# A change to a kernel

A Trainium2 kernel in Tile. Each change is traced through the code before it is run; then its result is given, and at the end why.

## The inputs

From the reference program:

~~~python
D_MODEL = 1024
BATCH = 1
SEQ = 512
DEPTH = 1
N_HEADS = 8
HEAD_DIM = 64
ATTN_WIDTH = N_HEADS * HEAD_DIM
MOBA_BLOCK = 256
MOBA_TOPK = 3
Q_BLOCK = 128
POOL_WINDOWS = (2, 4, 8, 16)
N_POOL_GROUPS = 4
POOL_WIDTH = D_MODEL // 2
POOL_GROUP = POOL_WIDTH // N_POOL_GROUPS
N_BUCKETS = 32
MAX_DISTANCE = 128
D_FF = 2816
CONV_WIDTH = 3
N_BRANCHES = 2
ALPHA = (2.0 * DEPTH) ** 0.25
BETA = (8.0 * DEPTH) ** -0.25
LN_EPS = 1e-5
IN_COLS = 3 * ATTN_WIDTH + POOL_WIDTH + N_BRANCHES * D_MODEL
NEG = -1e30
kernel_name = "hybrid_moba_pool_gated_deepnorm"
_drawn_inputs = setup_inputs
def setup_inputs(seed: int = 0) -> dict:
    key = jax.random.key(seed)
    ks = jax.random.split(key, 20)
    f32 = jnp.float32
    nrm = lambda k, shape, s: jax.random.normal(k, shape, f32) * s
    x = jax.random.normal(ks[0], (BATCH, SEQ, D_MODEL), f32)
    w_in = nrm(ks[1], (DEPTH, D_MODEL, IN_COLS), D_MODEL ** -0.5)
    col_scale = jnp.ones((IN_COLS,), f32).at[2 * ATTN_WIDTH:3 * ATTN_WIDTH].set(BETA)
    w_in = w_in * col_scale
    rel_bias = nrm(ks[2], (N_HEADS, N_BUCKETS), 0.5)
    w_pool_group = nrm(ks[3], (DEPTH, N_POOL_GROUPS, POOL_GROUP, POOL_GROUP), POOL_GROUP ** -0.5)
    pool_scale = 1.0 + nrm(ks[4], (DEPTH, POOL_WIDTH), 0.02)
    w_branch_attn = nrm(ks[5], (DEPTH, ATTN_WIDTH, D_MODEL), ATTN_WIDTH ** -0.5 * BETA)
    w_branch_pool = nrm(ks[6], (DEPTH, POOL_WIDTH, D_MODEL), POOL_WIDTH ** -0.5 * BETA)
    w_out = nrm(ks[7], (DEPTH, D_MODEL, D_MODEL), D_MODEL ** -0.5 * BETA)
    ln1_g = 1.0 + nrm(ks[8], (DEPTH, D_MODEL), 0.02)
    ln1_b = nrm(ks[9], (DEPTH, D_MODEL), 0.02)
    w_ffn_in = nrm(ks[10], (DEPTH, D_MODEL, 2 * D_FF), D_MODEL ** -0.5)
    conv_w = nrm(ks[11], (DEPTH, CONV_WIDTH, D_FF), CONV_WIDTH ** -0.5)
    conv_b = nrm(ks[12], (DEPTH, D_FF), 0.01)
    w_ffn_out = nrm(ks[13], (DEPTH, D_FF, D_MODEL), D_FF ** -0.5 * BETA)
    ln2_g = 1.0 + nrm(ks[14], (DEPTH, D_MODEL), 0.02)
    ln2_b = nrm(ks[15], (DEPTH, D_MODEL), 0.02)
    return {"x": x, "w_in": w_in, "rel_bias": rel_bias, "w_pool_group": w_pool_group,
            "pool_scale": pool_scale, "w_branch_attn": w_branch_attn, "w_branch_pool": w_branch_pool,
            "w_out": w_out, "ln1_g": ln1_g, "ln1_b": ln1_b, "w_ffn_in": w_ffn_in,
            "conv_w": conv_w, "conv_b": conv_b, "w_ffn_out": w_ffn_out,
            "ln2_g": ln2_g, "ln2_b": ln2_b}
def setup_inputs(seed=0):
    import zlib
    import numpy as np
    out = dict(_drawn_inputs(seed))
    spreads = {}
    factors = {'rel_bias': 8.0,
     'pool_scale': 25.232,
     'w_branch_attn': 3.195,
     'ln1_g': 2.857,
     'ln1_b': 2.706,
     'conv_b': 22.808,
     'ln2_g': 8.253,
     'ln2_b': 8.231}
    for name, (base, spread) in spreads.items():
        noise = np.random.default_rng([zlib.crc32(name.encode()), seed]).standard_normal(out[name].shape)
        drawn = base * np.exp(spread * noise) if base else spread * noise
        out[name] = __import__('jax').numpy.asarray(drawn.astype(out[name].dtype))
    for name, factor in factors.items():
        out[name] = (out[name] * factor).astype(out[name].dtype)
    return out
~~~

## The kernel

This version passes the check below.

~~~python
import math
from contextlib import ExitStack
import concourse.bass as bass
import concourse.tile as tile
from concourse import mybir
from concourse._compat import with_exitstack
F32 = mybir.dt.float32
F32R = mybir.dt.float32r
AF = mybir.ActivationFunctionType
ALU = mybir.AluOpType
PSUM = bass.MemoryType.PSUM
P = 128
S = 512
D = 1024
KT = D // P
NT = S // P
H = 8
DH = 64
DFF = 2816
NF = DFF // P
POOL_WINDOWS = (2, 4, 8, 16)
N_BUCKETS = 32
MAX_DISTANCE = 128
ALPHA = 2.0 ** 0.25
EPS = 1e-5
NEG = -1e30
STRIP = 640
PAD = 16
LEAD = 3
RING = 5
TMP = 4
PLAIN = (3, 2)
WARM = 7
KH = NF // 2
TAIL = 8
GSEVEN = 4
SEVEN = tuple(range(4, 18))
AHEAD = {"A": 4, "X": 5, "D": 6}
PRODUCTS = ("T3", "B11", "B21", "T1", "T2", "B22", "T4")
@with_exitstack
def layer_kernel(ctx: ExitStack, tc: tile.TileContext, xT, x, w_v, w_c, rel_bias, invcnt, w_group,
                 pscale, w_br, w_out, lnr, w_fi, convp, w_fo, out):
    nc = tc.nc
    const = ctx.enter_context(tc.tile_pool(name="const", bufs=1))
    wp = ctx.enter_context(tc.tile_pool(name="wp", bufs=1))
    edge = ctx.enter_context(tc.tile_pool(name="edge", bufs=1, side="right"))
    edge.tile([P, 8], F32, name="edge_t")
    actp = ExitStack()
    act = actp.enter_context(tc.tile_pool(name="act", bufs=1, side="right"))
    ps = ctx.enter_context(tc.tile_pool(name="ps", bufs=8, space=PSUM))
    dram = ctx.enter_context(tc.tile_pool(name="dram", bufs=1, space=bass.MemoryType.DRAM))
    def bank(name):
        return ps.tile([P, S], F32, tag="ps", name=name)
    def flip(v):
        (pst, pn), (_, n) = v.ap
        return bass.AP(tensor=v.tensor, offset=v.offset + P - 1, ap=[[pst, pn], [P, n // P], [-1, P]])
    def split(hi, lo, src, copy=None):
        if copy:
            copy(hi, src)
        else:
            nc.scalar.activation(hi, src, AF.Copy)
        state["lo"] = nc.vector.tensor_tensor(lo, src, hi.bitcast(F32), op=ALU.subtract)
        return state["lo"]
    pairs = S // P
    first = {"q": 0, "k": 4, "p": 8, "g": 12}
    chunks = [w_v[c] for c in range(4)]
    at = {}
    pair_of = {}
    def add(key, *tiles):
        at[key] = len(chunks)
        chunks.extend(tiles)
    def add_seven(key, *two):
        pair_of[key] = two
        for q in "AXDY":
            add((*key, q), (key, q))
    for j in PLAIN:
        add(("p", j), w_c[first["p"] + j])
    add_seven(("i", 0), w_c[first["p"]], w_c[first["p"] + 1])
    for p in range(pairs):
        add_seven(("i", 1 + p), w_c[first["q"] + p], w_c[first["k"] + p])
    fill = [("g", 8 * g + f) for f in range(GSEVEN) for g in range(2)]
    for n, j in fill:
        add((n, j), w_c[first[n] + j])
    for f in range(KT - 1):
        add(("br", f), w_br[f])
    for f in range(GSEVEN, KT):
        add_seven(("g", f), w_c[first["g"] + f], w_c[first["g"] + KT + f])
    add(("br", KT - 1), w_br[KT - 1])
    WO0 = len(chunks)
    chunks += [w_out[k * P:(k + 1) * P, :] for k in range(KT)]
    FI0 = len(chunks)
    for f in range(NF):
        if f in SEVEN:
            add_seven(("f", f), w_fi[2 * f], w_fi[2 * f + 1])
        else:
            add(("f", f, "a"), w_fi[2 * f])
            add(("f", f, "u"), w_fi[2 * f + 1])
    FO0 = len(chunks)
    chunks += [(p, c) for p in PRODUCTS for c in range((KH + 1) // 2)]
    ready = {}
    state = {"next": 0, "limit": WO0 - 1}
    def fetch(pool=None, early=None):
        i = state["next"]
        state["next"] = i + 1
        for q, ahead in AHEAD.items():
            while coming[q]:
                key = coming[q][0]
                n, f = key
                if not homes.get((n, q)) or at[n, f, q] > i + (ahead if q != "A" or (n, f - 1) in pair_of else 0):
                    break
                fetch_raw(coming[q].pop(0), q)
        if isinstance(chunks[i], tuple):
            ready[i] = (fetch_fo if i >= FO0 else fetch_seven)(i, *chunks[i])
            return
        raw = wp.tile([P, D], F32, tag="wraw", name=f"wraw{i}", bufs=3)
        if pool is None:
            hi = wp.tile([P, D], F32R, tag="whi", name=f"whi{i}", bufs=RING)
            lo = wp.tile([P, D], F32R, tag="wlo", name=f"wlo{i}", bufs=RING)
        else:
            hi = pool.tile([P, D], F32R, name=f"whi{i}")
            lo = pool.tile([P, D], F32R, name=f"wlo{i}")
        parts = 2 if early else 1
        for c in range(parts):
            sl = slice(c * (D // parts), (c + 1) * (D // parts))
            (nc.scalar if early else nc.sync).dma_start(raw[:, sl], chunks[i][:, sl])
            split(hi[:, sl], lo[:, sl], raw[:, sl], fast if early and c == 0 else None)
            if c == 0 and early:
                early()
        ready[i] = (hi, lo)
    raws = {}
    pending = []
    coming = {q: list(pair_of) for q in "DAX"}
    def araw(f):
        return wp.tile([P, D], F32, tag="wraw", name=f"araw{f}", bufs=3)
    homes = {(n, "A"): araw for n in "igf"}
    def fetch_raw(key, q):
        a, u = pair_of[key]
        r = raws[key, q] = homes[key[0], q](key[1])
        if q == "A":
            nc.sync.dma_start(r, a)
        elif q == "D":
            nc.sync.dma_start(r, u[:, S:])
        else:
            v = r.rearrange("p (a c) -> p a c", a=2)
            (pst, pn), (est, _) = u.ap
            nc.sync.dma_start(v, bass.AP(tensor=u.tensor, offset=u.offset, ap=[[pst, pn], [0, 2], [est, S]]))
            state["acc"] = nc.gpsimd.dma_start(
                v, bass.AP(tensor=a.tensor, offset=a.offset, ap=[[pst, pn], [u.offset + S - a.offset, 2], [est, S]]),
                accum_op=ALU.add)
    def fetch_seven(i, key, q):
        n = S if q == "D" else D
        raw = raws[key, "A" if q == "Y" else q]
        if q == "Y":
            for c, o in ((slice(0, S), raws[key, "X"][:, S:]), (slice(S, D), raw[:, :S])):
                nc.vector.tensor_tensor(raw[:, c], o, raw[:, c], op=ALU.add)
        hi = wp.tile([P, D], F32R, tag="whi", name=f"whi{i}", bufs=RING)[:, :n]
        lo = wp.tile([P, D], F32R, tag="wlo", name=f"wlo{i}", bufs=RING)[:, :n]
        split(hi, lo, raw)
        return hi, lo
    def half(name, sl):
        return w_fo[int(name[1]) - 1, 2 - int(name[2])][:, sl]
    def piece(c):
        return slice(c * D, min((c + 1) * D, KH * S))
    def fetch_fo(i, name, c):
        sl = piece(c)
        n = sl.stop - sl.start
        step = {"T3": "=B11", "B11": "+B12", "T1": "+B22", "T2": "+B21", "T4": None}
        if name in step:
            raw = tw[:, sl]
        else:
            raw = wp.tile([P, D], F32, tag="wraw", name=f"wraw{i}", bufs=3)[:, :n]
            nc.sync.dma_start(raw, half(name, sl))
        hi = wp.tile([P, D], F32R, tag="whi", name=f"whi{i}", bufs=RING)[:, :n]
        lo = wp.tile([P, D], F32R, tag="wlo", name=f"wlo{i}", bufs=RING)[:, :n]
        split(hi, lo, raw)
        then = step.get(name)
        if then and then[0] == "+":
            nc.gpsimd.dma_start(raw, half(then[1:], sl), accum_op=ALU.add)
        elif then:
            nc.sync.dma_start(raw, half(then[1:], sl))
        return hi, lo
    def weights(i):
        while state["next"] <= min(i + LEAD, state["limit"]):
            fetch()
        return ready[i]
    def mm3(out_, w, a, start, stop, pin=False, **kw):
        (wh, wl), (ah, al) = w, a
        ins = nc.tensor.matmul(out_, wh, ah, start=start, stop=False, **kw)
        if pin:
            tc.keep_in_program_order(ins)
        nc.tensor.matmul(out_, wh, al, start=False, stop=False, **kw)
        nc.tensor.matmul(out_, wl, ah, start=False, stop=stop, **kw)
    def split3(v, a):
        return tuple(t.rearrange("p (a c) -> p a c", a=a) for t in v)
    t1, t2 = slice(0, 256), slice(256, 512)
    k1, k2 = slice(0, 4), slice(4, 8)
    parts = ("nT1", "T3", "nT2", "T4")
    def flush():
        if pending:
            pending.pop()()
    def t_form(n, tt, b11, b12, b21, b22):
        if n in ("nT1", "T3"):
            v, a = {"nT1": (b11, b11), "T3": (b12, b22)}[n]
            nc.vector.tensor_tensor(v, a, b12, op=ALU.subtract)
        else:
            v, a = {"nT2": (b22, b11), "T4": (b21, b22)}[n]
            nc.vector.scalar_tensor_tensor(v, a, -1.0, v, op0=ALU.mult, op1=ALU.subtract)
        split(*tt[n], v)
    def s_mm(key, q, part, act_, b, start, pin=False):
        wh, wl = split3(weights(at[(*key, q)]), 4 if q == "D" else KT)
        for k in range(4):
            mm3(b, (wh[:, 4 * part + k, :], wl[:, 4 * part + k, :]), (act_[0][:, k, :], act_[1][:, k, :]),
                start and k == 0, k == 3, pin and k == 0, skip_group_check=not start)
    def seven(key, whole, tt, y, u, done, between=None):
        ba, bb, bc = (bank(f"s{q}{key[0]}{key[1]}") for q in "abc")
        chain, low, c11 = ba[:, 256:], bb[:, :256], bc[:, :256]
        def b_(k, t):
            return whole[0][:, k, t], whole[1][:, k, t]
        s_mm(key, "A", 0, b_(k1, t1), chain, True)
        nc.scalar.activation(y, chain, AF.Copy)
        s_mm(key, "A", 1, b_(k2, t1), c11, True)
        flush()
        s_mm(key, "X", 0, tt["T3"], low, True)
        nc.scalar.activation(u[:, t2], low, AF.Copy)
        s_mm(key, "Y", 0, tt["nT2"], chain, False)
        nc.scalar.activation(u[:, t1], chain, AF.Copy)
        s_mm(key, "D", 0, tt["T4"], low, False)
        nc.vector.tensor_tensor(u[:, t1], u[:, t1], low, op=ALU.add)
        if between:
            between()
        s_mm(key, "X", 1, tt["nT1"], chain, False, between)
        nc.vector.tensor_tensor(u[:, t2], u[:, t2], chain, op=ALU.add)
        state["add"] = nc.vector.tensor_tensor(ba[:, t1], y, c11, op=ALU.add)
        def close():
            s_mm(key, "Y", 1, b_(k2, t2), chain, False, between)
            done(ba, u)
        pending.append(close)
    def fast(hi, src):
        for copy, c in ((nc.vector.tensor_copy, slice(0, 192)), (first_copy, slice(192, 512))):
            copy(hi[:, c], src[:, c])
    def first_copy(hi, src):
        nc.scalar.activation(hi, src, AF.Copy)
    xT_hi = act.tile([P, KT, S], F32R, tag="actT_hi", name="xT_hi")
    xT_lo = act.tile([P, KT, S], F32R, tag="actT_lo", name="xT_lo")
    keepp = ExitStack()
    zT = keepp.enter_context(tc.tile_pool(name="keepz", bufs=1)).tile([P, 4, S], F32, name="zT")
    attn = ExitStack()
    av = attn.enter_context(tc.tile_pool(name="av", bufs=3, side="right", reuse_waits="tile"))
    strips = {}
    wg_raw = av.tile([P, 4, P], F32, tag="strip", name="wg_raw")
    pooling = ExitStack()
    pb = pooling.enter_context(tc.tile_pool(name="pb", bufs=1, side="right", reuse_waits="tile"))
    phase = ExitStack()
    pw = phase.enter_context(tc.tile_pool(name="pw", bufs=1, reuse_waits="tile"))
    pw.tile([P, 16], F32, name="pw_gap")
    ti = {n: tuple(pw.tile([P, 4, 256], F32R, name=f"i{n}_{q}") for q in ("hi", "lo")) for n in parts}
    pw.tile([P, 48], F32, name="pw_gap2")
    xr = [pw.tile([P, 4, S], F32, name=f"xr{n}") for n in range(2)]
    eps_t = const.tile([P, 1], F32, name="eps_t")
    nc.gpsimd.memset(eps_t, EPS)
    dummy = const.tile([P, 1], F32, name="dummy")
    nc.scalar.activation(dummy, eps_t, AF.Copy)
    warm = const.tile([P, S], mybir.dt.bfloat16, name="warm")
    nc.vector.memset(warm, 0.0)
    wb_ = bank("warm_ps")
    for i in range(WARM):
        nc.tensor.matmul(wb_, warm[:, :P], warm, start=True, stop=True)
    def load_x(kt, xk, c=slice(0, S), copy=None):
        state["x"] = nc.sync.dma_start(xk[:, c], xT[kt * P:(kt + 1) * P, c])
        state["xlo"] = split(xT_hi[:, kt, c], xT_lo[:, kt, c], xk[:, c], copy)
    for kt in range(KT):
        xk = xr[kt // 4][:, kt % 4, :]
        if kt == 0:
            load_x(kt, xk, slice(0, 256), nc.vector.tensor_copy)
            fetch(early=lambda: load_x(kt, xk, slice(256, 512), nc.vector.tensor_copy))
        else:
            load_x(kt, xk)
            if kt % 2 == 0:
                fetch()
    behind = ExitStack()
    behind.enter_context(tc.issue_after(state["x"].ins))
    rel = const.tile([H, N_BUCKETS], F32, name="rel")
    nc.sync.dma_start(rel, rel_bias)
    cinv = const.tile([P, PAD], F32, name="cinv")
    nc.sync.dma_start(cinv, bass.AP(tensor=invcnt.tensor, offset=invcnt.offset, ap=[[0, P], [1, PAD]]))
    psc = const.tile([P, 4], F32, name="psc")
    nc.sync.dma_start(psc, pscale)
    cvp = const.tile([P, NF, 4], F32, name="cvp")
    nc.sync.dma_start(cvp, convp)
    ident = const.tile([P, P], F32, name="ident")
    nc.gpsimd.memset(ident, 1.0)
    nc.gpsimd.affine_select(ident, ident, pattern=[[-1, P]], base=0, channel_multiplier=1,
                            compare_op=ALU.is_equal, fill=0.0)
    nc.sync.dma_start(wg_raw, w_group)
    wg_hi, wg_lo = (pb.tile([P, 4, P], F32R, name=f"wg_{q}") for q in ("hi", "lo"))
    split(wg_hi, wg_lo, wg_raw)
    behind.close()
    F_d = dram.tile([H, STRIP], F32, name="F_d")
    def load_strip(h):
        strips[h] = av.tile([P, S], F32, tag="strip", name=f"strip{h}")
        nc.gpsimd.dma_start(strips[h], bass.AP(tensor=F_d.tensor, offset=F_d.offset + h * STRIP,
                                               ap=[[1, P], [1, S]]))
    def make_table():
        F_sb = av.tile([P, S], F32, tag="strip", name="F_sb")
        neg = av.tile([P, S], F32, tag="strip", name="neg")
        nc.gpsimd.memset(neg[:H, :STRIP - S], NEG)
        (pst, pn), _ = rel.ap
        runs, lo_ = _bucket_runs(), 0
        while runs:
            b, n = runs.pop(0)
            step = 0
            if n == 1:
                while runs and runs[0] == [b + n, 1]:
                    step, n = -1, n + 1
                    runs.pop(0)
            at_ = rel.offset + b - step * (n - 1)
            nc.vector.tensor_copy(F_sb[:H, S - lo_ - n:S - lo_],
                                  bass.AP(tensor=rel.tensor, offset=at_, ap=[[pst, pn], [step, n]]))
            lo_ += n
        return F_sb, neg
    def write_table(F_sb, neg):
        nc.gpsimd.dma_start(F_d[:, :S], F_sb[:H, :])
        nc.gpsimd.dma_start(F_d[:, S:], neg[:H, :STRIP - S])
    vv = av.tile([P, NT, H * DH], F32, name="vv", bufs=1)
    bs = [bank(f"v{j}") for j in range(NT)]
    for kt in range(KT):
        wh, wl = split3(weights(kt // 2), 2)
        wh, wl = wh[:, kt % 2, :], wl[:, kt % 2, :]
        xs_ = [(xT_hi[:, kt, j * P:(j + 1) * P], xT_lo[:, kt, j * P:(j + 1) * P]) for j in range(NT)]
        last = kt == KT - 1
        if last:
            for j in range(NT):
                mm3(bs[j], xs_[j], (wh, wl), False, True)
                nc.scalar.activation(vv[:, j, :], bs[j], AF.Copy)
        else:
            for n, (a, b) in enumerate(((0, 0), (1, 0), (0, 1))):
                for j in range(NT):
                    nc.tensor.matmul(bs[j], xs_[j][a], (wh, wl)[b], start=kt == 0 and n == 0, stop=False)
    gslot = {}
    dif = {}
    Q1 = {}
    K1 = {}
    KL = {}
    def head(h, *behind):
        p, e = divmod(h, 2)
        own, oth = slice(e * DH, (e + 1) * DH), slice((1 - e) * DH, (2 - e) * DH)
        qb, kb = raw_q[p], raw_k[p]
        Q1[h] = av.tile([P, S], F32R, tag="q1", name=f"q1_{h}")
        K1[h] = av.tile([P, S], F32R, tag="k1", name=f"k1_{h}")
        KL[h] = av.tile([P, S], F32R, tag="kl", name=f"kl_{h}")
        with ExitStack() as held:
            for ins in behind:
                held.enter_context(tc.issue_after(ins.ins))
            nc.scalar.activation(K1[h][own, :], kb[own, :], AF.Copy, scale=-1.0)
            nc.vector.scalar_tensor_tensor(KL[h][own, :], kb[own, :], -1.0, K1[h][own, :].bitcast(F32),
                                           op0=ALU.mult, op1=ALU.subtract)
            nc.scalar.activation(flip(Q1[h][own, :]), qb[own, :], AF.Copy, scale=DH ** -0.5)
            nc.vector.scalar_tensor_tensor(flip(Q1[h][oth, :]), qb[own, :], DH ** -0.5,
                                           flip(Q1[h][own, :]).bitcast(F32), op0=ALU.mult, op1=ALU.subtract)
        for t in (K1[h], KL[h]):
            nc.sync.dma_start(t[oth, :].bitcast(F32), t[own, :].bitcast(F32))
    sums = {}
    def pool_sum(j, b, sign=1.0, eng=None):
        eng = eng or nc.gpsimd
        w = POOL_WINDOWS[j]
        pt = pb.tile([P, PAD + S], F32, tag="tmp", name=f"pt{j}", bufs=TMP)
        nc.gpsimd.memset(pt[:, :PAD], 0.0)
        nc.scalar.activation(pt[:, PAD:], b, AF.Copy, scale=sign)
        cur, sh = pt, 1
        while sh < w:
            nxt = pb.tile([P, PAD + S], F32, tag="tmp", name=f"pw{j}_{sh}", bufs=TMP)
            o = 2 * sh - 1
            eng.tensor_tensor(nxt[:, o:], cur[:, o:], cur[:, o - sh:PAD + S - sh], op=ALU.add)
            cur, sh = nxt, 2 * sh
        sums[j] = pt, cur
    def pool_dif(j, *behind):
        w = POOL_WINDOWS[j]
        pt, cur = sums.pop(j)
        with ExitStack() as held:
            for ins in behind:
                held.enter_context(tc.issue_after(ins.ins))
            d = pb.tile([P, S], F32, tag="tmp", name=f"dif{j}", bufs=TMP)
            nc.vector.scalar_tensor_tensor(d, cur[:, PAD:], 1.0 / w, pt[:, PAD:], op0=ALU.mult, op1=ALU.subtract)
            nc.vector.tensor_tensor(d[:, :w - 1], cur[:, PAD:PAD + w - 1], cinv[:, :w - 1], op=ALU.mult)
            nc.vector.tensor_tensor(d[:, :w - 1], d[:, :w - 1], pt[:, PAD:PAD + w - 1], op=ALU.subtract)
            dd = pb.tile([P, 2, S], F32R, tag="dif", name=f"difs{j}", bufs=2)
            dif[j] = dd[:, 0, :], dd[:, 1, :]
            split(*dif[j], d)
    def pool_out(j):
        b = bank(f"zb{j}")
        mm3(b, (wg_hi[:, j, :], wg_lo[:, j, :]), dif[j], True, True)
        nc.scalar.activation(zT[:, j, :], b, AF.Copy, scale=psc[:, j:j + 1])
    def in_tile(kind, j):
        wh, wl = split3(weights(at[kind, j]), KT)
        b = bank(f"{kind}{j}")
        for kt in range(KT):
            mm3(b, (wh[:, kt, :], wl[:, kt, :]), (xT_hi[:, kt, :], xT_lo[:, kt, :]), kt == 0, kt == KT - 1)
        if kind == "p":
            pool_sum(j, b, eng=nc.vector if j == PLAIN[0] else None)
        else:
            gslot[j] = gates[:, len(gslot), :]
            nc.vector.tensor_copy(gslot[j], b)
    with tc.issue_after(state["xlo"].ins):
        t_form(parts[0], ti, xr[0][:, :, t1], xr[0][:, :, t2], xr[1][:, :, t1], xr[1][:, :, t2])
    for n in parts[1:]:
        t_form(n, ti, xr[0][:, :, t1], xr[0][:, :, t2], xr[1][:, :, t1], xr[1][:, :, t2])
    with tc.issue_after(state["lo"].ins):
        table = make_table()
    homes["i", "X"] = lambda n: xr[0][:, n % 2 * 2:n % 2 * 2 + 2, :].rearrange("p a c -> p (a c)")
    homes["i", "D"] = lambda n: xr[1][:, n % 2, :]
    raw_q = {}
    raw_k = {}
    in_tile("p", PLAIN[0])
    pool_dif(PLAIN[0])
    in_tile("p", PLAIN[1])
    def heads_done(p, ba):
        raw_q[p] = av.tile([P, S], F32, tag="rq", name=f"rq{p}")
        state["copy"] = nc.scalar.activation(raw_q[p], ba, AF.Copy)
    Ps = {}
    nms = {}
    exps = {}
    PTs = {}
    offs = [0, P, 3 * P, 6 * P]
    def scores(h):
        if h + 2 < H:
            load_strip(h + 2)
        pp = aw.tile([P, 10 * P], F32, tag="pp", name=f"pp{h}")
        nm = aw.tile([P, NT], F32, tag="nm", name=f"nm{h}")
        rs = aw.tile([P, NT], F32, tag="rs", name=f"rs{h}")
        b01 = bank(f"sc{h}_01")
        dst = [b01[:, :2 * P], b01[:, 2 * P:], bank(f"sc{h}_2")[:, :3 * P], bank(f"sc{h}_3")]
        for i in range(NT):
            n = max(2, i + 1) * P
            q = slice(i * P, (i + 1) * P)
            nc.tensor.matmul(dst[i], Q1[h][:, q], K1[h][:, :n], start=True, stop=False)
            nc.tensor.matmul(dst[i], Q1[h][:, q], KL[h][:, :n], start=False, stop=True)
        for i in range(NT):
            n = (i + 1) * P
            nc.vector.tensor_tensor_reduce(out=pp[:, offs[i]:offs[i] + n], in0=dst[i][:, :n],
                                           in1=strips[h][:, S - n:], scale=1.0, scalar=-3.0e38,
                                           op0=ALU.add, op1=ALU.max, accum_out=nm[:, i:i + 1])
        nms[h] = nc.vector.tensor_scalar(nm, nm, -1.0, None, op0=ALU.mult)
        for i in range(NT):
            n = (i + 1) * P
            exps[h] = nc.scalar.activation(pp[:, offs[i]:offs[i] + n], pp[:, offs[i]:offs[i] + n], AF.Exp,
                                           bias=nm[:, i:i + 1], accum_out=rs[:, i:i + 1])
        nc.vector.reciprocal(rs, rs)
        for i in range(NT):
            n = (i + 1) * P
            nc.gpsimd.tensor_scalar(pp[:, offs[i]:offs[i] + n], pp[:, offs[i]:offs[i] + n], rs[:, i:i + 1], 1.0,
                                    op0=ALU.mult, op1=ALU.mult)
        Ps[h] = pp
    for n in range(1 + pairs):
        if n == 0:
            u, done = xr[1][:, 3, :], lambda ba, u: pool_sum(0, ba)
        else:
            u = raw_k[n - 1] = av.tile([P, S], F32, tag="rk", name=f"rk{n - 1}")
            done = lambda ba, u, p=n - 1: heads_done(p, ba)
        seven(("i", n), (xT_hi, xT_lo), ti, xr[1][:, 2, n % 2 * 256:n % 2 * 256 + 256], u, done)
        if n == 0:
            pool_dif(PLAIN[1], state["add"])
            with tc.issue_after(state["acc"].ins):
                write_table(*table)
        elif n == 1:
            pool_dif(0, state["add"])
            pool_sum(1, xr[1][:, 3, :], -1.0)
            for j in PLAIN:
                pool_out(j)
        elif n == 2:
            pool_dif(1, state["add"])
            with tc.issue_after(state["acc"].ins):
                load_strip(0)
                load_strip(1)
            head(0, state["add"], state["copy"])
        elif n == 3:
            pool_out(0)
            pool_out(1)
            head(1, state["add"], state["copy"])
            pooling.close()
            aw = attn.enter_context(tc.tile_pool(name="aw", bufs=3, side="right", reuse_waits="tile"))
            scores(0)
    phase.close()
    keep = keepp.enter_context(tc.tile_pool(name="keep", bufs=1, reuse_waits="tile"))
    gates = keep.tile([P, 2 * GSEVEN, S], F32, name="gates")
    oT = keep.tile([P, 4, S], F32, name="oT")
    zT_hi = keep.tile([P, 4, S], F32R, name="zT_hi")
    zT_lo = keep.tile([P, 4, S], F32R, name="zT_lo")
    ap = attn.enter_context(tc.tile_pool(name="ap", bufs=2, reuse_waits="tile"))
    toff = {0: 0, 1: S, 3: S + 3 * P, 2: 2 * S}
    def trans(h):
        pp = Ps[h]
        PT = ap.tile([P, 10 * P], F32, tag="PT", name=f"PT{h}")
        bk = [bank(f"tr{h}_{n}") for n in range(3)]
        for kb in (0, 1, 3, 2):
            o = toff[kb]
            for i in range(kb, NT):
                c = o + (i - kb) * P
                nc.tensor.transpose(bk[c // S][:, c % S:c % S + P], pp[:, offs[i] + kb * P:offs[i] + (kb + 1) * P],
                                    ident)
        nc.scalar.activation(PT[:, :S], flip(bk[0]), AF.Copy)
        nc.vector.tensor_copy(PT[:, S:2 * S], flip(bk[1]))
        nc.vector.tensor_copy(PT[:, 2 * S:], flip(bk[2][:, :2 * P]))
        PTs[h] = PT
    def pv(p):
        b = bank(f"ob{p}")
        for kb in range(NT):
            n = (NT - kb) * P
            for e in range(2):
                h = 2 * p + e
                nc.tensor.matmul(b[e * DH:(e + 1) * DH, kb * P:], vv[:, kb, h * DH:(h + 1) * DH],
                                 PTs[h][:, toff[kb]:toff[kb] + n], start=kb == 0, stop=kb == NT - 1)
        state["o"] = nc.scalar.activation(oT[:, p, :], b, AF.Copy)
    scores(1)
    for h in range(H):
        if h + 2 < H:
            head(h + 2, nms[h], exps[h])
        if h < H - 1:
            in_tile(*fill.pop(0))
            flush()
        if h + 2 < H:
            scores(h + 2)
        trans(h)
        if h >= 4:
            with tc.issue_after(nms[h].ins), tc.issue_after(exps[h].ins):
                split(zT_hi[:, h - 4, :], zT_lo[:, h - 4, :], zT[:, h - 4, :])
        if h == H - 1:
            in_tile(*fill.pop(0))
        if h % 2:
            pv(h // 2)
    attn.close()
    bra = ExitStack()
    bp = bra.enter_context(tc.tile_pool(name="bp", bufs=1, reuse_waits="tile"))
    oT_hi = bp.tile([P, 4, S], F32R, name="oT_hi")
    oT_lo = bp.tile([P, 4, S], F32R, name="oT_lo")
    more = bp.tile([P, 4, S], F32, name="more")
    for k in range(4):
        split(oT_hi[:, k, :], oT_lo[:, k, :], oT[:, k, :])
    gxs = ExitStack()
    gx = gxs.enter_context(tc.tile_pool(name="gx", bufs=1, reuse_waits="tile"))
    gx.tile([P, 16], F32, name="gx_gap")
    tg = {"nT1": tuple(gx.tile([P, 4, 256], F32R, name=f"gnT1_{q}") for q in ("hi", "lo"))}
    gx.tile([P, 304], F32, name="gx_gap2")
    qraw = [gx.tile([P, D], F32, name=f"quad{n}") for n in range(4)]
    for n in parts[1:]:
        tg[n] = tuple(gx.tile([P, 4, 256], F32R, name=f"g{n}_{q}") for q in ("hi", "lo"))
    quads = [t.rearrange("p (k t) -> p k t", k=4) for t in qraw]
    for n, (k, t) in enumerate(((k1, t1), (k1, t2), (k2, t1), (k2, t2))):
        nc.gpsimd.dma_start(quads[n], xT[k.start * P:k.stop * P, t].rearrange("(k p) t -> p k t", p=P))
    state["limit"] = WO0 - 1
    branch = {}
    mts = {}
    def br_mm(f, br, b=None, ks=range(4), pin=False):
        wh, wl = split3(weights(at["br", f]), KT)
        b = b or bank(f"br{f}_{br}")
        for k in ks:
            src = (zT_hi[:, k, :], zT_lo[:, k, :]) if br else (oT_hi[:, k, :], oT_lo[:, k, :])
            mm3(b, (wh[:, 4 * br + k, :], wl[:, 4 * br + k, :]), src, k == 0, k == 3, pin and k == ks[0])
        return b
    def merged(f, a, b):
        nc.gpsimd.tensor_tensor(a, b, a, op=ALU.add)
        mts[f] = a
    unused = [more[:, n, :] for n in range(4)]
    forms = list(parts)
    for f in range(KT - 1):
        if f < GSEVEN:
            with tc.issue_after(state["o"].ins):
                for g in range(2):
                    nc.scalar.activation(gslot[8 * g + f], gslot[8 * g + f], AF.Sigmoid)
        for br in (1, 0):
            b = br_mm(f, br)
            if f < GSEVEN:
                t = gslot[8 * br + f]
                nc.vector.tensor_tensor(t, t, b, op=ALU.mult)
            else:
                t = branch[f, br] = unused.pop(0)
                nc.scalar.activation(t, b, AF.Copy)
        if f < GSEVEN:
            merged(f, gslot[f], gslot[8 + f])
            unused.append(gslot[8 + f])
        if f and forms:
            t_form(forms[0], tg, *quads)
            forms.pop(0)
            if not forms:
                homes["g", "X"] = lambda f: qraw[1 + 2 * (f % 2)]
                homes["g", "D"] = lambda f: qraw[2][:, f % 2 * S:(f % 2 + 1) * S]
    def gate_done(f, ba, u):
        if f < KT - 1:
            for br, v, scale in ((0, ba, 1.0), (1, u, -1.0)):
                nc.scalar.activation(v, v, AF.Sigmoid, scale=scale)
                nc.vector.tensor_tensor(branch[f, br], branch[f, br], v, op=ALU.mult)
            merged(f, branch[f, 0], branch[f, 1])
        else:
            for br, v, scale in ((0, ba, 1.0), (1, u, -1.0)):
                gslot[8 * br + f] = unused.pop(0)
                nc.scalar.activation(gslot[8 * br + f], v, AF.Sigmoid, scale=scale)
    last_bank = []
    def first_half():
        last_bank.append(br_mm(KT - 1, 1, None, range(2), True))
    for f in range(GSEVEN, KT):
        if f == KT - 1:
            state["limit"] = WO0 + RING - 1
        own = slice(f % 2 * 256, f % 2 * 256 + 256)
        seven(("g", f), (xT_hi, xT_lo), tg, zT[:, 0, own], qraw[0][:, f % 2 * S:(f % 2 + 1) * S],
              lambda ba, u, f=f: gate_done(f, ba, u), first_half if f == KT - 1 else None)
    bz = br_mm(f, 1, last_bank[0], range(2, 4), True)
    flush()
    gxs.close()
    ext = actp.enter_context(tc.tile_pool(name="ext", bufs=1, side="right"))
    mx_hi = act.tile([P, KT, S], F32R, tag="actT_hi", name="mx_hi")
    mx_lo = act.tile([P, KT, S], F32R, tag="actT_lo", name="mx_lo")
    for k in range(KT - 1):
        split(mx_hi[:, k, :], mx_lo[:, k, :], mts[k])
    for br, b in ((1, bz), (0, br_mm(f, 0, pin=True))):
        nc.vector.tensor_tensor(gslot[8 * br + f], gslot[8 * br + f], b, op=ALU.mult)
    merged(f, gslot[f], gslot[8 + f])
    split(mx_hi[:, f, :], mx_lo[:, f, :], mts[f])
    bra.close()
    keepp.close()
    hw = ctx.enter_context(tc.tile_pool(name="hw", bufs=1, reuse_waits="tile"))
    xs = hw.tile([P, NT, D], F32, name="xs")
    for i in range(NT):
        nc.gpsimd.dma_start(xs[:, i, :], x[i * P:(i + 1) * P, :])
    def ln_rows(r):
        t = hw.tile([P, 2, D], F32, tag="lnb", name=f"lnb{r}")
        nc.gpsimd.dma_start(t, bass.AP(tensor=lnr.tensor, offset=lnr.offset + r * D, ap=[[0, P], [D, 2], [1, D]]))
        nc.gpsimd.tensor_scalar(t[:, 0, :], t[:, 0, :], -0.5, None, op0=ALU.mult)
        return t
    lnb = ln_rows(0)
    ypool = ctx.enter_context(tc.tile_pool(name="ypool", bufs=1, reuse_waits="tile"))
    ytiles = [ypool.tile([P, S], F32, name=f"y{j}") for j in range(2)]
    hp = ExitStack()
    hTp = hp.enter_context(tc.tile_pool(name="hTp", bufs=1, reuse_waits="tile"))
    hT_hi = hTp.tile([P, KT, S], F32R, name="hT_hi")
    hT_lo = hTp.tile([P, KT, S], F32R, name="hT_lo")
    hr = ExitStack()
    hraw = hr.enter_context(tc.tile_pool(name="hr", bufs=1, reuse_waits="tile")).tile([P, KT, S], F32, name="hraw")
    st = const.tile([P, NT, 4, 6], F32, name="st")
    mv = const.tile([P, NT, 2], F32, name="mv")
    rstd = const.tile([P, NT, 2], F32, name="rstd")
    def add_residual(i, c0, c1, b):
        sl = xs[:, i, c0:c1]
        nc.vector.scalar_tensor_tensor(sl, sl, ALPHA, b, op0=ALU.mult, op1=ALU.add)
        for q in range(c0 // 256, c1 // 256):
            nc.vector.bn_stats(st[:, i, q, :], xs[:, i, q * 256:(q + 1) * 256])
    def moments(i):
        mu, var = mv[:, i, 0:1], mv[:, i, 1:2]
        nc.vector.bn_aggr(mv[:, i, :], st[:, i].rearrange("p a b -> p (a b)"))
        nc.scalar.activation(rstd[:, i, 0:1], var, AF.Sqrt, bias=eps_t)
        shifted = st[:, i, 0, 0:1]
        nc.vector.tensor_scalar(shifted, var, EPS, None, op0=ALU.add)
        return mu, shifted
    def invert(i, var, pin=lambda ins: ins):
        r, t = rstd[:, i, 0:1], rstd[:, i, 1:2]
        pin(nc.vector.reciprocal(r, r))
        pin(nc.vector.scalar_tensor_tensor(t, r, var, r, op0=ALU.mult, op1=ALU.mult))
        pin(nc.vector.scalar_tensor_tensor(t, t, 3.0, r, op0=ALU.subtract, op1=ALU.mult))
        return t
    def centre(i, c, mu):
        return nc.vector.scalar_tensor_tensor(xs[:, i, c], xs[:, i, c], mu, lnb[:, 0, c],
                                              op0=ALU.subtract, op1=ALU.mult)
    def rescale(i, c, r):
        return nc.vector.scalar_tensor_tensor(xs[:, i, c], xs[:, i, c], r, lnb[:, 1, c], op0=ALU.mult, op1=ALU.add)
    left, right, most, rest = (slice(a, b) for a, b in ((0, 512), (512, D), (512, 768), (768, D)))
    def scale_out(i):
        mu, var = moments(i)
        centre(i, slice(0, D), mu)
        r = invert(i, var)
        nc.scalar.activation(xs[:, i, :], xs[:, i, :], AF.Copy, scale=r)
        nc.gpsimd.dma_start(out[i * P:(i + 1) * P, :], xs[:, i, :], accum_op=ALU.add)
    def share_out(i):
        mu, var = moments(i)
        centre(i, slice(0, D), mu)
        r = invert(i, var)
        nc.scalar.activation(xs[:, i, right], xs[:, i, right], AF.Copy, scale=r)
        rescale(i, left, r)
        nc.gpsimd.tensor_tensor(xs[:, i, right], xs[:, i, right], lnb[:, 1, right], op=ALU.add)
    def finish(i):
        pin = tc.keep_in_program_order
        mu, var = moments(i)
        pin(centre(i, right, mu))
        r = invert(i, var, pin)
        nc.scalar.activation(xs[:, i, rest], xs[:, i, rest], AF.Copy, scale=r)
        pin(centre(i, left, mu))
        nc.gpsimd.tensor_tensor(xs[:, i, rest], xs[:, i, rest], lnb[:, 1, rest], op=ALU.add)
        pin(rescale(i, left, r))
        pin(rescale(i, most, r))
    def ln1_vec(i, wb):
        for n in range(2):
            add_residual(i, n * 512, (n + 1) * 512, wb[n])
        mu, var = moments(i)
        for c in (left, right):
            centre(i, c, mu)
        r = invert(i, var)
        for c in (left, right):
            rescale(i, c, r)
    def ln1_T(i):
        for n in range(2):
            b = bank(f"ht{i}_{n}")
            for k in range(4):
                kt = 4 * n + k
                nc.tensor.transpose(b[:, k * P:(k + 1) * P], xs[:, i, kt * P:(kt + 1) * P], ident)
            b = b.rearrange("p (a c) -> p a c", a=4)
            split(hT_hi[:, 4 * n:4 * n + 4, i * P:(i + 1) * P], hT_lo[:, 4 * n:4 * n + 4, i * P:(i + 1) * P], b)
            nc.scalar.activation(hraw[:, 4 * n:4 * n + 4, i * P:(i + 1) * P], b, AF.Copy)
    def wo_mm(wb, i, k):
        wh, wl = ready[WO0 + k]
        t = slice(i * P, (i + 1) * P)
        for n in range(2):
            c = slice(n * 512, (n + 1) * 512)
            mm3(wb[n], (mx_hi[:, k, t], mx_lo[:, k, t]), (wh[:, c], wl[:, c]), k == 0, k == KT - 1)
    wb = {i: [bank(f"wo{i}_{n}") for n in range(2)] for i in range(2)}
    for k in range(KT):
        while state["next"] < min(WO0 + KT, WO0 + k + 1 + LEAD):
            fetch(ext if state["next"] >= WO0 + RING else None)
        for i in range(2):
            wo_mm(wb[i], i, k)
    ln1_vec(0, wb[0])
    ln1_vec(1, wb[1])
    wb[2] = [bank(f"wo2_{n}") for n in range(2)]
    for k in range(KT):
        wo_mm(wb[2], 2, k)
    ln1_T(0)
    ln1_T(1)
    ln1_vec(2, wb[2])
    wb[3] = [bank(f"wo3_{n}") for n in range(2)]
    for k in range(KT):
        wo_mm(wb[3], 3, k)
        if k < RING:
            state["limit"] = FI0 + k
            fetch()
    ln1_vec(3, wb[3])
    def fi_mm(j, b, t):
        wh, wl = split3(weights(at["f", j // 2, "au"[j % 2]]), KT)
        for kt in range(KT):
            mm3(b[:, t], (wh[:, kt, :], wl[:, kt, :]), (hT_hi[:, kt, t], hT_lo[:, kt, t]), kt == 0, kt == KT - 1)
    def gated(j, a, u, sign=None):
        y = ytiles[j % 2]
        nc.scalar.activation(y, a, AF.Identity, bias=cvp[:, j, 3:4], scale=cvp[:, j, 2:3])
        nc.vector.scalar_tensor_tensor(y[:, 1:], a[:, :S - 1], cvp[:, j, 1:2], y[:, 1:], op0=ALU.mult, op1=ALU.add)
        nc.vector.scalar_tensor_tensor(y[:, 2:], a[:, :S - 2], cvp[:, j, 0:1], y[:, 2:], op0=ALU.mult, op1=ALU.add)
        nc.scalar.activation(y, y, AF.Gelu)
        if sign:
            nc.vector.scalar_tensor_tensor(fT[:, j, :], y, sign, u, op0=ALU.mult, op1=ALU.mult)
        else:
            nc.vector.tensor_tensor(fT[:, j, :], y, u, op=ALU.mult)
    def side(kh, c, t):
        return fT[:, kh * KH + c.start:kh * KH + c.stop, t]
    def side_split(n, c, src):
        split(sd[n][0][:, c, :], sd[n][1][:, c, :], src)
    def rd(c):
        return rb if c.start == 8 else ra[:, c, :]
    actp.close()
    fw = ctx.enter_context(tc.tile_pool(name="fw", bufs=1, side="right", reuse_waits="tile"))
    fT = fw.tile([P, NF, S], F32, name="fT")
    spp = ExitStack()
    sp = spp.enter_context(tc.tile_pool(name="sp", bufs=1, side="right", reuse_waits="tile"))
    tt = {n: tuple(sp.tile([P, 4, 256], F32R, name=f"{n}_{q}") for q in ("hi", "lo"))
          for n in ("nT1", "T3", "nT2", "T4")}
    sp.tile([P, 48], F32, name="sp_gap")
    NC = (KH + 1) // 2
    cuts = [slice(k, min(k + 4, KH)) for k in range(0, KH, 4)]
    hb = {}
    for j in range(RING):
        hb[j] = bank(f"fi{j}")
        fi_mm(j, hb[j], t1)
        if j == 0:
            ln1_T(2)
        elif j == RING - 2:
            ln1_T(3)
    for j in range(RING):
        state["limit"] = FI0 + RING + j
        fi_mm(j, hb[j], t2)
        if j % 2:
            gated(j // 2, hb[j - 1], hb[j])
    for n in parts:
        t_form(n, tt, *(hraw[:, k, t] for k in (k1, k2) for t in (t1, t2)))
    state["limit"] = len(chunks) - 1
    hr.close()
    xus = ExitStack()
    xu = xus.enter_context(tc.tile_pool(name="xu", bufs=1, reuse_waits="tile"))
    homes["f", "X"] = lambda f: xu.tile([P, D], F32, tag="xraw", name=f"xraw{f}", bufs=2)
    homes["f", "D"] = lambda f: xu.tile([P, S], F32, tag="draw", name=f"draw{f}", bufs=2)
    last = max(SEVEN)
    for f in range(RING // 2, last + 1):
        if f in SEVEN:
            y = xu.tile([P, 256], F32, tag="p1", name=f"p1f{f}", bufs=2)
            seven(("f", f), (hT_hi, hT_lo), tt, y, fT[:, f, :], lambda ba, u, f=f: gated(f, ba, u, -1.0))
            continue
        for j in range(max(RING, 2 * f), 2 * f + 2):
            hb[j] = bank(f"fi{j}")
            fi_mm(j, hb[j], slice(0, S))
            flush()
        gated(f, hb[2 * f], hb[2 * f + 1])
    spread = []
    for f in range(last + 1, NF):
        for j in range(2 * f, 2 * f + 2):
            hb[j] = bank(f"fi{j}")
            fi_mm(j, hb[j], slice(0, S))
            if pending:
                pending.pop()()
                xus.close()
                spp.close()
                sq = ctx.enter_context(tc.tile_pool(name="sq", bufs=1, side="right", reuse_waits="tile"))
                tw = sq.tile([P, KH * S], F32, name="tw")
                sd = [tuple(sq.tile([P, KH, 256], F32R, name=f"sd0_{q}") for q in ("hi", "lo"))]
                rb = sq.tile([P, 3, 256], F32, name="rb")
                ra = hw.tile([P, 8, 256], F32, tag="lnb", name="ra")
                pieces = list(range(NC))
                early = list(cuts)
            elif pieces:
                c = piece(pieces.pop(0))
                nc.sync.dma_start(tw[:, c], half("B22", c))
                nc.gpsimd.dma_start(tw[:, c], half("B12", c), accum_op=ALU.add)
        gated(f, hb[2 * f], hb[2 * f + 1])
        if early:
            c = early.pop(0)
            nc.vector.tensor_tensor(rd(c), side(0, c, t1), side(0, c, t2), op=ALU.subtract)
            side_split(0, c, rd(c))
            spread.append(c)
        for c in list(spread):
            if f >= KH + c.stop - 1 and (f > last + 1):
                spread.remove(c)
                nc.vector.tensor_tensor(side(0, c, t2), side(1, c, t2), side(0, c, t2), op=ALU.subtract)
                nc.vector.scalar_tensor_tensor(rd(c), side(1, c, t2), -1.0, rd(c),
                                               op0=ALU.mult, op1=ALU.subtract)
    assert not pieces and not early and not spread
    nc.scalar.activation(dummy, cvp[:, 0, :1], AF.Sqrt, bias=eps_t, scale=0.0)
    hp.close()
    fp = ctx.enter_context(tc.tile_pool(name="fp", bufs=1, reuse_waits="tile"))
    sd.append(tuple(fp.tile([P, KH, 256], F32R, name=f"sd1_{q}") for q in ("hi", "lo")))
    def prep_b22(c):
        nc.vector.scalar_tensor_tensor(rd(c), rd(c), -1.0, side(1, c, t1), op0=ALU.mult, op1=ALU.subtract)
        side_split(1, c, rd(c))
    prep = [lambda c: side_split(1, c, side(0, c, t1)),
            lambda c: side_split(0, c, side(1, c, t1)),
            lambda c: side_split(1, c, side(0, c, t2)),
            lambda c: side_split(0, c, rd(c)),
            prep_b22,
            lambda c: side_split(0, c, side(1, c, t2)),
            None]
    def operands(n, i, k):
        wh, wl = ready[FO0 + n * NC + k // 2]
        o = (k % 2) * S
        t = slice(i * P, (i + 1) * P)
        h, l = sd[n % 2]
        return (h[:, k, t], l[:, k, t]), wh[:, o:o + S], wl[:, o:o + S]
    def fo_mm(n, b, i, k, start, stop, c=slice(0, S), skip=False):
        a, wh, wl = operands(n, i, k)
        mm3(b, a, (wh[:, c], wl[:, c]), start, stop, skip_group_check=skip)
    def product(n, bs, start=True):
        for k in range(KH):
            if k % 2 == 0:
                weights(FO0 + n * NC + k // 2)
            if prep[n] and k % 4 == 1:
                prep[n](cuts[k // 4])
            for i in range(2):
                fo_mm(n, bs[i], i, k, start and k == 0, k == KH - 1, skip=not start)
    def gather(i, c0, c1, b, sign, first, last):
        sl = xs[:, i, c0:c1]
        if first:
            nc.vector.scalar_tensor_tensor(sl, sl, ALPHA, b, op0=ALU.mult,
                                           op1=ALU.add if sign > 0 else ALU.subtract)
        else:
            nc.vector.tensor_tensor(sl, sl, b, op=ALU.add if sign > 0 else ALU.subtract)
        if last:
            for q in range(c0 // 256, c1 // 256):
                nc.vector.bn_stats(st[:, i, q, :], xs[:, i, q * 256:(q + 1) * 256])
    def gather_all(bs, *parts):
        for i in range(2):
            for row, col, sign, first, last in parts:
                gather(2 * row + i, col * S, (col + 1) * S, bs[i], sign, first, last)
    def store(i):
        for eng, cs in ((nc.sync, left), (nc.scalar, right)):
            eng.dma_start(out[i * P:(i + 1) * P, cs], xs[:, i, cs])
    bank_a, bank_d, bank_e = ([bank(f"fo{q}{i}") for i in range(2)] for q in "ade")
    bank_b = [bank(f"fob{i}") for i in range(2)]
    product(0, bank_e)
    gather_all(bank_e, (1, 0, -1, True, False))
    gather(3, S, D, bank_e[1], 1, True, False)
    product(1, bank_a)
    gather_all(bank_a, (0, 1, 1, True, False))
    product(2, bank_b)
    gather_all(bank_b, (0, 1, 1, False, True))
    product(3, bank_d)
    gather_all(bank_d, (1, 0, -1, False, False))
    product(4, bank_a, False)
    gather_all(bank_a, (0, 0, -1, True, False), (1, 0, -1, False, True))
    gather(2, S, D, bank_a[0], 1, True, False)
    gather(3, S, D, bank_a[1], 1, False, False)
    product(5, bank_d, False)
    lnb = ln_rows(2)
    for i in range(2):
        nc.sync.dma_start(out[i * P:(i + 1) * P, :], lnb[:, 1, :])
    gather_all(bank_d, (0, 0, -1, False, True))
    for i in range(2):
        scale_out(i)
    cut = [bank(f"fo_cut{c}") for c in range(2)]
    def last_mm(k, c):
        fo_mm(6, cut[c][:, :256], 1, k, k == 0, k == KH - 1, slice(c * 256, (c + 1) * 256))
    kc = KH - TAIL
    for k in range(KH):
        if k % 2 == 0:
            weights(FO0 + 6 * NC + k // 2)
        fo_mm(6, bank_e[0], 0, k, False, k == KH - 1, skip=True)
        if k < kc:
            last_mm(k, 0)
            last_mm(k, 1)
    gather(2, S, D, bank_e[0], 1, False, True)
    share_out(2)
    store(2)
    for c in range(2):
        for k in range(kc, KH):
            last_mm(k, c)
        gather(3, S + c * 256, S + c * 256 + 256, cut[c][:, :256], 1, False, True)
    finish(3)
    store(3)
def _bucket_runs():
    b = _bucket_of_dist()
    runs = []
    for v in b:
        if runs and runs[-1][0] == v:
            runs[-1][1] += 1
        else:
            runs.append([int(v), 1])
    return runs
def _bucket_of_dist():
    import numpy as np
    n = np.arange(S)
    max_exact = N_BUCKETS // 2
    nf = np.maximum(n, 1).astype(np.float64)
    large = max_exact + np.floor(np.log(nf / max_exact) / math.log(MAX_DISTANCE / max_exact)
                                 * (N_BUCKETS - max_exact) + 1e-9).astype(np.int64)
    return np.where(n < max_exact, n, np.minimum(large, N_BUCKETS - 1))
def kernel(x, w_in, rel_bias, w_pool_group, pool_scale, w_branch_attn, w_branch_pool, w_out, ln1_g, ln1_b,
           w_ffn_in, conv_w, conv_b, w_ffn_out, ln2_g, ln2_b):
    import numpy as np
    import concourse.bacc as bacc
    from concourse.bass_utils import run_bass_kernel_spmd
    c = np.ascontiguousarray
    x2 = np.asarray(x)[0]
    wi = np.asarray(w_in)[0]
    def cols(w):
        k, n = w.shape
        return c(w.reshape(k // P, P, n // P, P).transpose(2, 1, 0, 3)).reshape(n // P, P, k)
    fi = np.asarray(w_ffn_in)[0]
    fi = np.stack([fi[:, :DFF].reshape(D, NF, P), fi[:, DFF:].reshape(D, NF, P)], axis=2).reshape(D, 2 * DFF)
    fo = np.asarray(w_ffn_out)[0]
    arrays = {
        "xT": c(x2.T),
        "x": c(x2),
        "w_v": c(wi[:, 1024:1536].reshape(4, 2, P, 512).transpose(0, 2, 1, 3)).reshape(4, P, D),
        "w_c": cols(np.concatenate([wi[:, :1024], wi[:, 1536:]], axis=1)),
        "rel_bias": np.asarray(rel_bias),
        "invcnt": (1.0 / np.arange(1, PAD + 1, dtype=np.float32)).reshape(1, PAD),
        "w_group": c(np.asarray(w_pool_group)[0].transpose(1, 0, 2)),
        "pscale": c(np.asarray(pool_scale)[0].reshape(4, P).T),
        "w_br": cols(np.concatenate([np.asarray(w_branch_attn)[0], np.asarray(w_branch_pool)[0]], axis=0)),
        "w_out": c(np.asarray(w_out)[0]),
        "lnr": c(np.stack([np.asarray(a)[0] for a in (ln1_g, ln1_b, ln2_g, ln2_b)])),
        "w_fi": cols(fi),
        "convp": c(np.concatenate([np.asarray(conv_w)[0], np.asarray(conv_b)], axis=0)
                   .reshape(4, NF, P).transpose(2, 1, 0)),
        "w_fo": c(fo.reshape(2, KH, P, 2, S).transpose(0, 3, 2, 1, 4)).reshape(2, 2, P, KH * S),
    }
    nc = bacc.Bacc("TRN2", target_bir_lowering=False, num_devices=1)
    args = {n: nc.dram_tensor(f"in_{n}", a.shape, mybir.dt.from_np(a.dtype), kind="ExternalInput").ap()
            for n, a in arrays.items()}
    out = nc.dram_tensor("out_0", (S, D), F32, kind="ExternalOutput").ap()
    with tile.TileContext(nc, schedule_with_timeline_sim=True) as tc:
        layer_kernel(tc, out=out, **args)
    r = run_bass_kernel_spmd(nc, [{f"in_{n}": a for n, a in arrays.items()}], core_ids=[0])
    return r.results[0]["out_0"].reshape(1, S, D)
~~~

## The check

Each version is built for the chip and then run in the instruction-level simulator with its race detector on. The run must end, and the outputs must be finite and agree with the reference within bounds. A version can fail by a data race, a semaphore race, a deadlock, NaN or inf, wrong values, a read of memory that it has not written, or a refusal by the build. The simulator fills memory that was never written with NaN and refuses most reads of bytes that still belong to an earlier tile. Tile gives a tile its slot at its first write; tiles of one tag take their slots in the order in which the code first writes them, while other ready work may be reordered; a deadlock over slots is found when the kernel is built.

## Change 1, to the kernel above

~~~diff
--- before.py
+++ after.py
@@ -106,6 +106,8 @@
             while coming[q]:
                 key = coming[q][0]
                 n, f = key
+                if (n, f, q) == ("i", 1, "X"):
+                    ahead = 3
                 if not homes.get((n, q)) or at[n, f, q] > i + (ahead if q != "A" or (n, f - 1) in pair_of else 0):
                     break
                 fetch_raw(coming[q].pop(0), q)
@@ -370,7 +372,7 @@
         while sh < w:
             nxt = pb.tile([P, PAD + S], F32, tag="tmp", name=f"pw{j}_{sh}", bufs=TMP)
             o = 2 * sh - 1
-            eng.tensor_tensor(nxt[:, o:], cur[:, o:], cur[:, o - sh:PAD + S - sh], op=ALU.add)
+            state["sum"] = eng.tensor_tensor(nxt[:, o:], cur[:, o:], cur[:, o - sh:PAD + S - sh], op=ALU.add)
             cur, sh = nxt, 2 * sh
         sums[j] = pt, cur
     def pool_dif(j, *behind):
@@ -411,7 +413,8 @@
     raw_q = {}
     raw_k = {}
     in_tile("p", PLAIN[0])
-    pool_dif(PLAIN[0])
+    behind_sum = ExitStack()
+    behind_sum.enter_context(tc.issue_after(state["sum"].ins))
     in_tile("p", PLAIN[1])
     def heads_done(p, ba):
         raw_q[p] = av.tile([P, S], F32, tag="rq", name=f"rq{p}")
@@ -458,15 +461,17 @@
             done = lambda ba, u, p=n - 1: heads_done(p, ba)
         seven(("i", n), (xT_hi, xT_lo), ti, xr[1][:, 2, n % 2 * 256:n % 2 * 256 + 256], u, done)
         if n == 0:
-            pool_dif(PLAIN[1], state["add"])
+            behind_sum.close()
+            pool_dif(PLAIN[0], state["add"])
             with tc.issue_after(state["acc"].ins):
                 write_table(*table)
         elif n == 1:
+            pool_out(PLAIN[0])
+            pool_dif(PLAIN[1], state["add"])
+            pool_sum(1, xr[1][:, 3, :], -1.0)
+        elif n == 2:
+            pool_out(PLAIN[1])
             pool_dif(0, state["add"])
-            pool_sum(1, xr[1][:, 3, :], -1.0)
-            for j in PLAIN:
-                pool_out(j)
-        elif n == 2:
             pool_dif(1, state["add"])
             with tc.issue_after(state["acc"].ins):
                 load_strip(0)
~~~

### Trace

1. The diff, in order.
   - `fetch`: for key `("i", 1, "X")`, `ahead` becomes 3. It touches the time of one X raw load into `xr[0]`.
   - `pool_sum`: the ring of adds now records `state["sum"]`. No memory changes.
   - After `in_tile("p", PLAIN[0])`: `pool_dif(PLAIN[0])` is removed, and an `issue_after` block on `state["sum"]` opens before `in_tile("p", PLAIN[1])`. It touches tag `tmp` (pool `pb`, `bufs=TMP`, 4), tag `dif` (`bufs=2`) and the vector queue.
   - Loop n == 0: the block closes, and `pool_dif(3, ...)` stands where `pool_dif(2, ...)` stood.
   - Loop n == 1: `pool_out(3)`, `pool_dif(2)` and `pool_sum(1)`; `pool_dif(0)` leaves.
   - Loop n == 2: `pool_out(2)`, `pool_dif(0)`, then `pool_dif(1)`.

2. The `ahead` hunk. Chunk indices: `w_v` takes 0 to 3, p3 is 4, p2 is 5, i0 takes A 6, X 7, D 8, Y 9, and i1 takes A 10, X 11, D 12, Y 13. With `ahead` 5, the X raw of i1 is loaded at i = 6; with 3, at i = 8. Chunk 11 reads `raws[key, "X"]` at i = 11, so the entry exists first. Does the changed `ahead` leak? It stays 3 for later X keys within the same call. At i = 8, i2's X is at 15, so neither 3 nor 5 admits it. The next call takes `ahead` afresh from `AHEAD.items()`. The home is `xr[0][:, 2:4, :]` for n = 1, whose x data is last read by the `t_form` calls, traced earlier. This hunk closes.

3. `state["sum"]` after the first plain tile. For j = 3, `eng=nc.vector if j == PLAIN[0]` gives the vector engine, so the last add (sh = 8) is a vector instruction. `issue_after` draws edges only to later instructions on that engine. The add depends on `pt3` and `pw3_4`, both earlier, so the edges alone make no cycle. While the block is open, `pool_sum(2)` runs on gpsimd and reassigns `state["sum"]`, but the context already holds the first instruction. This closes.

4. Slots of `tmp`, pool_sum(3), w = 16. Tiles in code order: `pt3`, `pw3_1`, `pw3_2`, `pw3_4`, `pw3_8`. The first four fill the four slots. `pw3_8` is written from `pw3_4`; by then `pw3_1` has had its last read, in the add that wrote `pw3_2`, so its slot is free. Remaining live after the sum: `pt3` and `pw3_8`, since `sums[j] = pt, cur` holds them for `pool_dif(3)`. Two slots are free.

5. Next in code order is `in_tile("p", 2)`, which calls `pool_sum(2)` at once, w = 8, tiles `pt2`, `pw2_1`, `pw2_2`, `pw2_4`.
   - `pt2` is first written by `nc.gpsimd.memset(pt[:, :PAD], 0.0)` and takes slot three.
   - `pw2_1` is written from `pt2` and takes slot four. Live: `pt3`, `pw3_8`, `pt2`, `pw2_1`.
   - `pw2_2` is written by an add that reads `pw2_1` twice. It needs a slot while `pw2_1` is still live, and `pt2` must stay for `pool_dif(2)`.
   
   Can any of the four be free by then? `pw2_1` is not, because the very add that writes `pw2_2` reads it. `pt2` is not, because `pool_dif(2)` now comes at n == 1. `pt3` and `pw3_8` have as their last readers the lines of `pool_dif(3)`, now traced after `seven(("i", 0), ...)`.

6. Could the scheduler pull `pool_dif(3)` forward to free them? Its first vector instruction writes `d = pb.tile(... tag="tmp", name=f"dif{j}", bufs=TMP)`. `dif3` is itself a `tmp` tile, first written in code order after `pw2_2` and `pw2_4`. So `pw2_2` waits for the release of `pt3` or `pw3_8`, that release waits for the reads in `pool_dif(3)`, and the first of these reads is the instruction that writes `dif3`, which comes behind `pw2_2` in the tag's order. Even if the order were ignored, no slot is left: four tiles are live and `dif3` would be a fifth if `pw2_1` has been written. This is a cycle on every schedule that keeps the tag's order.

7. Comparison with the lines before the change, to test the count. There `pool_dif(3)` followed `pool_sum(3)` with `pt3`, `pw3_8` and `dif3` live, three of four, and all three were released by its own vector and split reads. `pool_sum(2)` then peaked at `pt2` plus two stages, three of four. The count of 4 is consistent with that code and falls one short now.

8. The remaining places in the same tag. In `seven(("i", 1), ...)`, `flush()` runs the pending `pool_sum(0)`: `pt0`, `pw0_1` while `pt2`, `pw2_4` await `pool_dif(2)`. That makes four, and `dif2` would be the fifth, written by the instruction that reads `pt2` and `pw2_4`. This is a second cycle, independent of the first. After it, `pool_sum(1)` would need `pt1`, `pw1_1`, `pw1_2` beside `pt0` and `pw0_1`, again five.

9. Tag `dif`, two buffers: order `difs3`, `difs2`, `difs0`, `difs1`. `difs0` needs `difs3`, read by `pool_out(3)` at n == 1, earlier in code. `difs1` needs `difs2`, read by `pool_out(2)` at n == 2, earlier. This tag closes. `pool_out(0)` and `pool_out(1)` at n == 3 come after their splits.

10. The other reads. `state["add"]` exists when `pool_dif(3, state["add"])` is traced, since `seven` sets it. `xr[1][:, 3, :]` is still read by `pool_sum(1)` at n == 1, after `close` of i0 in the flush of i1. `state["acc"]` is set by the X load of i0 and later ones. No data order is lost here.

11. Weighing. The slot cycle of steps 5 and 6 comes first and does not depend on timing: five `tmp` tiles must be live and four slots exist, with the release behind a later tile of the same tag. Step 8 repeats it. Cycles over slots are found when the kernel is built, so the forecast is that the build reports a deadlock before anything is simulated.

Verdict before the run: it deadlocks (chance of passing: 2 in 100).

### Result

The version deadlocked.

~~~text
DeadlockException: Deadlock detected!
Tile pw2_2_424 (needed by I-425, InstTensorTensor from kernel.py::375) is waiting for a slot of tag 'tmp' of pool 'pb' (bufs=4); all of that tag's slots are held by pt2_419, pt3_377, pw2_1_422, pw3_8_386.
Tile wraw27_1068 (needed by I-1071, InstDMACopy from kernel.py::127) is waiting for a slot of tag 'wraw' of pool 'wp' (bufs=3); all of that tag's slots are held by araw3_593, araw4_731, wraw26_1049.
Tile strip3_1131 (needed by I-1132, InstDMACopy from kernel.py::303) is waiting for a slot of tag 'strip' of pool 'av' (bufs=3); all of that tag's slots are held by strip0_820, strip1_822, strip2_970.
Tile whi19_753 (needed by I-755, InstActivation from kernel.py::61) is waiting for a slot of tag 'whi' of pool 'wp' (bufs=5); all of that tag's slots are held by whi14_598, whi15_615, whi16_619, whi17_688, whi18_736.
If the tiles on a line above must be live at the same time, raise bufs= for their tag or give some of them another tag.
  line 974, in kernel: with tile.TileContext(nc, schedule_with_timeline_sim=True) as tc:
~~~

## Trying a fix

Steps 5, 6 and 8 found it: `pw2_2` lacks a slot because `pt3`, `pw3_8`, `pt2` and `pw2_1` hold all four `tmp` slots, and `dif3` queues behind. Only `pt` and the final sum should use `tmp`: intermediates can borrow `dif`, and `d` can borrow `rq`, without extra space.

~~~diff
--- before.py
+++ after.py
@@ -371,5 +371,8 @@
         cur, sh = pt, 1
         while sh < w:
-            nxt = pb.tile([P, PAD + S], F32, tag="tmp", name=f"pw{j}_{sh}", bufs=TMP)
+            if 2 * sh < w:
+                nxt = pb.tile([P, 2 * S], F32, tag="dif", name=f"pw{j}_{sh}", bufs=2)[:, :PAD + S]
+            else:
+                nxt = pb.tile([P, PAD + S], F32, tag="tmp", name=f"pw{j}_{sh}", bufs=TMP)
             o = 2 * sh - 1
             state["sum"] = eng.tensor_tensor(nxt[:, o:], cur[:, o:], cur[:, o - sh:PAD + S - sh], op=ALU.add)
@@ -382,5 +385,5 @@
             for ins in behind:
                 held.enter_context(tc.issue_after(ins.ins))
-            d = pb.tile([P, S], F32, tag="tmp", name=f"dif{j}", bufs=TMP)
+            d = av.tile([P, S], F32, tag="rq", name=f"dif{j}")
             nc.vector.scalar_tensor_tensor(d, cur[:, PAD:], 1.0 / w, pt[:, PAD:], op0=ALU.mult, op1=ALU.subtract)
             nc.vector.tensor_tensor(d[:, :w - 1], cur[:, PAD:PAD + w - 1], cinv[:, :w - 1], op=ALU.mult)
~~~

`tmp` now peaks at four: two retained tiles for each of two sums. In `dif`, `pw1_1` follows `pool_out(3)`, and `difs0` and `difs1` follow `pool_out(2)`. In `rq`, the order `dif3`, `dif2`, `rq0`, `dif0`, `dif1`, `rq1` needs only earlier releases. The byte total stays the same. The remaining risks are mixed F32 and F32R tiles in `dif`, or another scheduling cycle that the build stopped before showing; neither looks likely. Chance of passing: 86 in 100.

The patched version passed the check.

The pass confirms that the borrowed slots close the `tmp` cycle and that sharing `dif` and `rq` builds no new one; the patched version was not run on a chip. It cures the fault and keeps every hunk of the change. It gives up some freedom between queues: `pw1_1` now waits for a `dif` slot, and `rq1` for an `rq` slot that `dif0` or `dif1` held. The two edits were not tested apart.

## Why change 1 failed

The rule: a tag with `bufs` slots can hold no more live tiles than that, and while a tile of that tag waits for a slot, an instruction that would free one cannot do so if it must first write a tile of the same tag that comes later in the code than the waiting one. It comes from the message and from the check's statement that tiles of one tag are first written in code order. Before the change, each `pool_dif` stood ahead of the next sum that needed its slots: `pool_dif(PLAIN[0])` before `in_tile("p", PLAIN[1])`, and `pool_dif(0, ...)` before `pool_sum(1, ...)`.

On a chip. The build stops while the instructions are being ordered, so no program exists and nothing reaches a chip.

The trace in hindsight. Steps 4 to 6 decided it, and they hold.

Step 2 is false at "the X raw of i1 is loaded at i = 6". Chunk 6 is fetched by `weights(3)` in the `vv` loop, before `homes["i", "X"]` is set, so the loop in `fetch` breaks there. Before the change the load comes at i = 7, where 11 is within 7 + 5. The figure of 8 after the change is right.

The second fault of step 8 recounts correctly, but no run shows it on its own. The patched version has neither: only `pt{j}` and the final sum use `tmp`, so at most four of its tiles are live, and `dif{j}` takes its slot from `rq`.

To carry over. When a change moves the last readers of tiles later in the code, list the live tiles of that tag at each first write in between and compare with `bufs`. Count also any tile of the same tag that the freeing instruction itself writes.
